# A change to a kernel

A Trainium2 kernel in Tile. Each change is traced through the code before it is run; then its result is given, and at the end why.

## The inputs

From the reference program:

~~~python
D_MODEL = 1024
BATCH = 1
SEQ = 512
DEPTH = 1
CHUNK = 64
N_HEADS = 16
N_KV_HEADS = 4
HEAD_DIM = 64
WINDOW = 128
WINDOW_CHUNKS = WINDOW // CHUNK
N_BUCKETS = 32
MAX_DISTANCE = 128
LRU_WIDTH = D_MODEL
LRU_BLOCKS = 16
LRU_BLOCK = LRU_WIDTH // LRU_BLOCKS
CONV_WIDTH = 4
LRU_C = 8.0
D_FF = 2816
RMS_EPS = 1e-6
Q_W = N_HEADS * HEAD_DIM
KV_W = N_KV_HEADS * HEAD_DIM
IN_W = Q_W + 2 * KV_W + 2 * LRU_WIDTH
N_BRANCHES = 2
NEG_INF = -1e30
kernel_name = "hybrid_rglru_swa_sink_macaron"
_drawn_inputs = setup_inputs
def setup_inputs(seed: int = 0) -> dict:
    key = jax.random.key(seed)
    ks = jax.random.split(key, 32)
    f32 = jnp.float32
    L, D = DEPTH, D_MODEL
    def nrm(k, shape, scale):
        return jax.random.normal(k, shape, f32) * scale
    def gain(k):
        return 1.0 + 0.05 * jax.random.normal(k, (L, D), f32)
    a0 = jax.random.uniform(ks[10], (L, LRU_WIDTH), f32, 0.9, 0.999)
    return {
        "x": jax.random.normal(ks[0], (BATCH, SEQ, D), f32),
        "ffn1_pre_g": gain(ks[1]),
        "ffn1_w1": nrm(ks[2], (L, D, D_FF), D ** -0.5),
        "ffn1_w3": nrm(ks[3], (L, D, D_FF), D ** -0.5),
        "ffn1_w2": nrm(ks[4], (L, D_FF, D), D_FF ** -0.5),
        "ffn1_post_g": gain(ks[5]),
        "mix_pre_g": gain(ks[6]),
        "w_in": nrm(ks[7], (L, D, IN_W), D ** -0.5),
        "conv_w": nrm(ks[8], (L, CONV_WIDTH, LRU_WIDTH), CONV_WIDTH ** -0.5),
        "conv_b": nrm(ks[9], (L, LRU_WIDTH), 0.02),
        "rg_a_w": nrm(ks[11], (L, LRU_BLOCKS, LRU_BLOCK, LRU_BLOCK), LRU_BLOCK ** -0.5),
        "rg_a_b": nrm(ks[12], (L, LRU_WIDTH), 0.1),
        "rg_x_w": nrm(ks[13], (L, LRU_BLOCKS, LRU_BLOCK, LRU_BLOCK), LRU_BLOCK ** -0.5),
        "rg_x_b": nrm(ks[14], (L, LRU_WIDTH), 0.1),
        "lru_lambda": jnp.log(a0) - jnp.log1p(-a0),
        "w_lru_out": nrm(ks[15], (L, LRU_WIDTH, D), LRU_WIDTH ** -0.5),
        "attn_sinks": nrm(ks[16], (L, N_HEADS), 0.5),
        "rel_bias": nrm(ks[17], (N_BUCKETS, N_HEADS), 0.5),
        "w_attn_out": nrm(ks[18], (L, Q_W, D), Q_W ** -0.5),
        "w_gate": nrm(ks[19], (L, D, N_BRANCHES * D), D ** -0.5),
        "b_gate": nrm(ks[20], (L, N_BRANCHES * D), 0.1),
        "w_o": nrm(ks[21], (L, D, D), D ** -0.5),
        "mix_post_g": gain(ks[22]),
        "ffn2_pre_g": gain(ks[23]),
        "ffn2_w1": nrm(ks[24], (L, D, D_FF), D ** -0.5),
        "ffn2_w3": nrm(ks[25], (L, D, D_FF), D ** -0.5),
        "ffn2_w2": nrm(ks[26], (L, D_FF, D), D_FF ** -0.5),
        "ffn2_post_g": gain(ks[27]),
    }
def setup_inputs(seed=0):
    import zlib
    import numpy as np
    out = dict(_drawn_inputs(seed))
    spreads = {}
    factors = {'rg_a_b': 3.773, 'attn_sinks': 8.0, 'ffn2_post_g': 3.935}
    for name, (base, spread) in spreads.items():
        noise = np.random.default_rng([zlib.crc32(name.encode()), seed]).standard_normal(out[name].shape)
        drawn = base * np.exp(spread * noise) if base else spread * noise
        out[name] = __import__('jax').numpy.asarray(drawn.astype(out[name].dtype))
    for name, factor in factors.items():
        out[name] = (out[name] * factor).astype(out[name].dtype)
    return out
~~~

## The kernel

This version passes the check below.

~~~python
from contextlib import ExitStack
import numpy as np
import concourse.bass as bass
import concourse.tile as tile
from concourse import mybir
from concourse._compat import with_exitstack
from concourse.masks import make_identity
F32 = mybir.dt.float32
F32R = mybir.dt.float32r
AF = mybir.ActivationFunctionType
ALU = mybir.AluOpType
P = 128
SEQ = 512
D = 1024
KT = D // P
D_FF = 2816
FT = D_FF // P
NT = SEQ // P
N_HEADS = 16
N_KV = 4
HD = 64
N_BUCKETS = 32
EPS = 1e-6
NEG = -1e30
NREL = 383
V_CW, V_CB, V_BA, V_BX, V_LAM, V_BG, V_G1, V_SINK, V_N = 0, 32, 40, 48, 56, 64, 80, 88, 104
def _onehot():
    oh = np.zeros((N_BUCKETS, NREL + 1), np.float32)
    for c in range(NREL):
        rel = c - 255
        n = abs(rel)
        if n < 8:
            b = n
        else:
            b = 8
            while b < 15 and n * n >= 64 << (b - 7):
                b += 1
        oh[b + (16 if rel > 0 else 0), c] = 1.0
    return oh
@with_exitstack
def hybrid_layer(ctx: ExitStack, tc: tile.TileContext, a: dict, out: bass.AP):
    nc = tc.nc
    act, dve, pool, pe, sp = nc.scalar, nc.vector, nc.gpsimd, nc.tensor, nc.sync
    cp = ctx.enter_context(tc.tile_pool(name="cp", bufs=1))
    sm = ctx.enter_context(tc.tile_pool(name="sm", bufs=4))
    sb = ctx.enter_context(tc.tile_pool(name="sb", bufs=NSLOT))
    pp = ctx.enter_context(tc.tile_pool(name="pp", bufs=8, space=bass.MemoryType.PSUM))
    uid = [0]
    def slot(shape, dt=F32, name="s"):
        uid[0] += 1
        return sb.tile(shape, dt, tag="slot", name=f"{name}_{uid[0]}")
    def bank(name="ps"):
        uid[0] += 1
        return pp.tile([P, 512], F32, tag="ps", name=f"{name}_{uid[0]}")
    def small(w, name="m", bufs=4):
        uid[0] += 1
        return sm.tile([P, w], F32, tag=f"sm{w}", name=f"{name}_{uid[0]}", bufs={1: 11, 4: 12}.get(w, bufs))
    def f32(ap):
        return ap.bitcast(F32)
    ident = cp.tile([P, P], F32, name="ident")
    vec = cp.tile([P, V_N], F32, name="vec")
    chalf = cp.tile([P, KT], F32, name="chalf")
    cneg = cp.tile([P, KT], F32, name="cneg")
    bhalf = cp.tile([P, 4 * KT + 8], F32, name="bhalf")
    bxh = cp.tile([P, 2, KT], F32, name="bxh")
    cp.tile([P, 176], F32, name="gap")
    sm.tile([P, 256], F32, name="gap2", bufs=1)
    uT = cp.tile([P, 2, KT, SEQ], F32R, name="uT")
    h = {}
    h_scr = tc.dram_tile([NT, P, D], F32, name="h_scr")
    def h_load(src):
        for t in range(NT):
            h[t] = slot([P, D], name="h")
            sp.dma_start(out=h[t], in_=src[t])
    order = []
    def want(name, n):
        order.extend((name, i) for i in range(n))
    paired = set()
    def want_ffn(na, nb, n):
        for i in range(n):
            order.extend([(na, i), (nb, i)])
        for i in range(n, FT, 2):
            paired.update(range(len(order), len(order) + 4))
            order.extend([(na, i), (na, i + 1), (nb, i), (nb, i + 1)])
    want_ffn("w1a", "w3a", NC1)
    want("w2a", FT)
    order += [("xr", i) for i in range(8)]
    order += [("wg", i) for i in range(8)]
    order += [("wk", 0), ("wk", 1), ("wv", 0), ("wv", 1)]
    order += [("wq", 0), ("wq", 1)]
    order += [("xg", i) for i in range(8)]
    att_units = [("lru", 0), ("wq", 2), ("wq", 3), ("lru", 1), ("wq", 4), ("wq", 5), ("lru", 2), ("lru", 3)]
    att_units += [("wq", 6), ("lru", 4), ("wq", 7), ("lru", 5), ("lru", 6), ("lru", 7)]
    att_units += [("wg", i) for i in range(8, 16)]
    order += att_units
    order += [("wao", i) for i in range(8)]
    want("wo", 8)
    want_ffn("w1b", "w3b", NC2)
    want("w2b", FT)
    st = {"dma": 0, "split": 0, "get": 0}
    raws, pairs = {}, {}
    loaded = set()
    def dma_one(k):
        if k not in loaded:
            nm, i = order[k]
            raws[k] = slot([P, D], name=f"raw_{nm}{i}")
            sp.dma_start(out=raws[k], in_=a[nm][i * P : (i + 1) * P, :])
            loaded.add(k)
    def dma_to(n):
        while st["dma"] < min(n, len(order)):
            dma_one(st["dma"])
            st["dma"] += 1
    def split_to(n):
        while st["split"] < min(n, len(order)) and st["split"] not in paired:
            k = st["split"]
            dma_to(k + 1)
            r = raws.pop(k)
            hi = slot([P, D], F32R, name="whi")
            lo = slot([P, D], F32R, name="wlo")
            act.activation(hi, r, AF.Copy)
            dve.tensor_tensor(out=lo, in0=r, in1=f32(hi), op=ALU.subtract)
            pairs[k] = (hi, lo)
            st["split"] += 1
    def get(nm, i, ahead=2, rawahead=3):
        k = st["get"]
        assert order[k] == (nm, i), (order[k], nm, i)
        dma_to(k + 1 + ahead)
        split_to(k + 1 + ahead)
        dma_to(st["split"] + rawahead)
        st["get"] += 1
        return pairs.pop(k)
    due = []
    now = [0]
    def later(n, fn, rank=1):
        uid[0] += 1
        due.append((now[0] + n, rank, uid[0], fn))
    def point(flush=False):
        now[0] += 1
        while True:
            first = min((d[0] for d in due), default=None)
            if first is None or (first > now[0] and not flush):
                return
            item = min(d for d in due if d[0] == first) if flush else min((d for d in due if d[0] <= now[0]), key=lambda d: d[1:])
            due.remove(item)
            item[3]()
    def split2(hi, lo, src):
        act.activation(hi, src, AF.Copy)
        dve.tensor_tensor(out=lo, in0=src, in1=f32(hi), op=ALU.subtract)
    def mm_feat(ps, w, c0=0, c1=SEQ, xh=None, xl=None):
        wh, wl = w
        for k in range(KT):
            s = slice(k * P, (k + 1) * P)
            h_ = uT[:, 0, k, c0:c1] if xh is None else xh[k][:, c0:c1]
            l_ = uT[:, 1, k, c0:c1] if xl is None else xl[k][:, c0:c1]
            pe.matmul(ps[:, c0:c1], wh[:, s], h_, start=k == 0, stop=False)
            pe.matmul(ps[:, c0:c1], wl[:, s], h_, start=False, stop=False)
            pe.matmul(ps[:, c0:c1], wh[:, s], l_, start=False, stop=k == KT - 1)
            if c1 - c0 == SEQ and k % 4 == 3:
                point()
    def unit(nm, i, **kw):
        w = get(nm, i)
        ps = bank("f")
        mm_feat(ps, w, **kw)
        return ps
    def mm_tok(acc, x, t, w, first, last, ns=(0, 1)):
        wh, wl = w
        c = slice(t * P, (t + 1) * P)
        for n in ns:
            s = slice(n * 512, (n + 1) * 512)
            pe.matmul(acc[n], x[:, 0, c], wh[:, s], start=first, stop=False)
            pe.matmul(acc[n], x[:, 0, c], wl[:, s], start=False, stop=False)
            pe.matmul(acc[n], x[:, 1, c], wh[:, s], start=False, stop=last)
    def rstd_of(ssq, scale=1.0, during=lambda q: None):
        n = ssq.shape[-1]
        w = 1 if n == 2 else n
        v, q, r, e, r2 = (small(w, x) for x in ("v", "q", "r", "e", "r2"))
        if n == 2:
            dve.tensor_scalar(out=v, in0=ssq[:, 0:1], scalar1=ssq[:, 1:2], scalar2=D * EPS, op0=ALU.add, op1=ALU.add)
        else:
            dve.tensor_scalar(out=v, in0=ssq, scalar1=D * EPS, scalar2=None, op0=ALU.add)
        act.activation(q, v, AF.Sqrt)
        during(q)
        dve.reciprocal(r, q)
        if w == 1:
            dve.scalar_tensor_tensor(out=e, in0=r, scalar=v, in1=r, op0=ALU.mult, op1=ALU.mult)
        else:
            dve.tensor_tensor(out=e, in0=r, in1=r, op=ALU.mult)
            dve.tensor_tensor(out=e, in0=e, in1=v, op=ALU.mult)
        s = scale * D**0.5
        dve.tensor_scalar(out=e, in0=e, scalar1=-0.5 * s, scalar2=1.5 * s, op0=ALU.mult, op1=ALU.add)
        dve.tensor_tensor(out=r2, in0=r, in1=e, op=ALU.mult)
        return r2
    def bcast(name):
        t = slot([P, D], name=f"bc_{name}")
        src = a[name]
        pool.dma_start(out=t, in_=bass.AP(tensor=src.tensor, offset=src.offset, ap=[[0, P], [1, D]]))
        return t
    def post_norm(acc, t, gpost, scale, dst, after=None):
        ss = small(2, "ss")
        fg = slot([P, D], name="fg")
        junk = slot([P, D], name="junk")
        cs = [slice(n * 512, (n + 1) * 512) for n in range(2)]
        for n, c in enumerate(cs):
            act.activation(junk[:, c], acc[n], AF.Square, accum_out=ss[:, n : n + 1])
        dve.tensor_tensor(out=fg[:, cs[0]], in0=acc[0], in1=gpost[:, cs[0]], op=ALU.mult)
        r = rstd_of(ss, scale, lambda q: dve.tensor_tensor(out=fg[:, cs[1]], in0=acc[1], in1=gpost[:, cs[1]], op=ALU.mult))
        for n in range(2):
            c = slice(n * 512, (n + 1) * 512)
            dve.scalar_tensor_tensor(out=dst[:, c], in0=fg[:, c], scalar=r, in1=h[t][:, c], op0=ALU.mult, op1=ALU.add)
            if after:
                after(n, c)
    def norms(acc, t, gpost, scale, gpre, spill):
        hg = slot([P, D], name="hg")
        junk = slot([P, D], name="junk")
        ss = small(2, "ss")
        def half(n, c):
            act.activation(junk[:, c], h[t][:, c], AF.Square, accum_out=ss[:, n : n + 1])
            dve.tensor_tensor(out=hg[:, c], in0=h[t][:, c], in1=gpre[:, c], op=ALU.mult)
        post_norm(acc, t, gpost, scale, h[t], half)
        if spill:
            sp.dma_start(out=h_scr[t], in_=h.pop(t))
        r = rstd_of(ss)
        dve.tensor_scalar(out=hg[:, :512], in0=hg[:, :512], scalar1=r, scalar2=None, op0=ALU.mult)
        act.activation(hg[:, 512:], hg[:, 512:], AF.Copy, scale=r)
        return hg
    def transpose_mm(hg):
        banks = []
        for half in range(2):
            ps = bank("tr")
            for k in range(4):
                kk = half * 4 + k
                pe.transpose(ps[:, k * P : (k + 1) * P], hg[:, kk * P : (kk + 1) * P], ident)
            banks.append(ps)
        return banks
    def transpose_out(banks, t, xf=None):
        c = slice(t * P, (t + 1) * P)
        for half, ps in enumerate(banks):
            ks = slice(half * 4, half * 4 + 4)
            v = ps.rearrange("p (k c) -> p k c", k=4)
            act.activation(uT[:, 0, ks, c], v, AF.Copy)
            dve.tensor_tensor(out=uT[:, 1, ks, c], in0=v, in1=f32(uT[:, 0, ks, c]), op=ALU.subtract)
        if xf:
            transpose_xf(banks, t, xf)
    def transpose_xf(banks, t, xf):
        for half, ps in enumerate(banks):
            v = ps.rearrange("p (k c) -> p k c", k=4)
            act.activation(xf[half, t // 2][:, :, (t % 2) * P : (t % 2 + 1) * P], v, AF.Copy)
    def tok_gemm(nm, xs, n, R, gpost_name, scale, gpre_name, first, x_to=None, xf=None, spill=False):
        F = n - R
        acc = {}
        w = {}
        def accs(t):
            if t not in acc:
                acc[t] = [bank("acc"), bank("acc")]
            return acc[t]
        pre = min(2, F)
        x_to = x_to or (lambda k: None)
        for k in range(pre):
            x_to(k + 1)
            w[k] = get(nm, k, ahead=pre - k + 1)
        if pre:
            for tt in ((0, 1), (2, 3)):
                for k in range(pre):
                    for t in tt:
                        mm_tok(accs(t), xs[k], t, w[k], k == 0, False)
                        if t % 2:
                            point()
        for k in range(pre, F):
            x_to(k + 2)
            w[k] = get(nm, k, ahead=2 + (R - 2) * (k + 1) // F)
            for t in range(NT):
                mm_tok(accs(t), xs[k], t, w[k], k == 0, False)
                if t % 2:
                    point()
        point(True)
        for k in range(F, n):
            x_to(k + 1)
            w[k] = get(nm, k, ahead=max(0, n - 1 - k), rawahead=2)
        gpost = bcast(gpost_name)
        gpre = bcast(gpre_name) if gpre_name else None
        us, trs = {}, {}
        split_to(st["get"] + len(first))
        dma_to(st["split"] + 2)
        for t in range(NT):
            for ns in ((0,), (1,)):
                for k in range(F, n):
                    mm_tok(accs(t), xs[k], t, w[k], k == 0, k == n - 1, ns)
            if not gpre_name:
                o = slot([P, D], name="o")
                def store(nn, c, t=t, o=o):
                    sp.dma_start(out=out[t * P : (t + 1) * P, c], in_=o[:, c])
                post_norm(acc[t], t, gpost, scale, o, store)
                continue
            if t == NT - 1:
                break
            if t >= 1:
                trs[t - 1] = transpose_mm(us[t - 1])
            if t == NT - 2:
                transpose_out(trs[t - 1], t - 1)
            us[t] = norms(acc[t], t, gpost, scale, gpre, spill)
            if t == NT - 2 and xf:
                transpose_xf(trs[t - 1], t - 1, xf)
            elif t == 1:
                transpose_out(trs[t - 1], t - 1, xf)
        if not gpre_name:
            return
        t = NT - 1
        ws, bs = [], []
        for i, key in enumerate(first):
            ws.append(get(*key, ahead=len(first) - 1 - i, rawahead=2))
            bs.append(bank("f"))
            if i == len(first) - 1:
                trs[t] = transpose_mm(us[t])
                transpose_out(trs[t], t)
                if xf:
                    transpose_xf(trs[t - 1], t - 1, xf)
                    transpose_xf(trs[t], t, xf)
            mm_feat(bs[i], ws[i], 0, 256)
            if i == 0:
                trs[t - 1] = transpose_mm(us[t - 1])
                us[t] = norms(acc[t], t, gpost, scale, gpre, spill)
                transpose_out(trs[t - 1], t - 1)
        get_ahead()
        for w_, b in zip(ws, bs):
            mm_feat(b, w_, 256, 512)
        return bs
    def get_ahead():
        split_to(st["get"] + 2)
        dma_to(st["split"] + 3)
    def silu_mul(ps1, ps3, R=None):
        t = slot([P, 2, SEQ], name="sw")
        if R is None:
            act.activation(t[:, 0, :], ps1, AF.Silu)
            dve.tensor_tensor(out=t[:, 1, :], in0=ps3, in1=t[:, 0, :], op=ALU.mult)
        else:
            dve.tensor_tensor(out=t[:, 0, :], in0=ps1, in1=R, op=ALU.mult)
            dve.tensor_tensor(out=t[:, 1, :], in0=ps3, in1=R, op=ALU.mult)
            act.activation(t[:, 0, :], t[:, 0, :], AF.Silu)
            dve.tensor_tensor(out=t[:, 1, :], in0=t[:, 1, :], in1=t[:, 0, :], op=ALU.mult)
        return t[:, 1, :]
    class Hidden:
        def __init__(self):
            self.f, self.t, self.done = [], {}, 0
        def to(self, n):
            while self.done < min(n, len(self.f)):
                hT = slot([P, 2, SEQ], F32R, name="hT")
                split2(hT[:, 0, :], hT[:, 1, :], self.f[self.done])
                self.f[self.done] = None
                self.t[self.done] = hT
                self.done += 1
        def __getitem__(self, k):
            return self.t[k]
    QH = 4 * P
    def mm_s(wa, x, ps, more=False):
        wh, wl = wa
        for k in range(4):
            s = slice(k * P, (k + 1) * P)
            xh, xl = x(0, k), x(1, k)
            first = k == 0 and not more
            pe.matmul(ps, wh[:, s], xh, start=first, stop=False, skip_group_check=True)
            pe.matmul(ps, wl[:, s], xh, start=False, stop=False, skip_group_check=True)
            pe.matmul(ps, wh[:, s], xl, start=False, stop=k == 3, skip_group_check=True)
        point()
    class Pairs:
        def __init__(self, na, nb, f0, X, hid):
            self.jobs = [(nm, f) for f in range(f0, FT, 2) for nm in (na, nb)]
            self.na, self.X, self.hid = na, X, hid
            self.k0 = order.index((na, f0))
            self.w, self.c1, self.ready = {}, {}, set()
        def raws(self, m):
            k = self.k0 + 2 * len(self.jobs)
            dma_to(min(self.k0 + 2 * m + 2, k) + max(0, m + 1 - len(self.jobs)))
        def prep(self, m, i, eng=None):
            if m >= len(self.jobs) or (m, i) in self.ready:
                return
            self.ready.add((m, i))
            k = self.k0 + 2 * m
            if i == 0:
                if k not in loaded or k + 1 not in loaded:
                    self.raws(m)
                s12, s34 = slot([P, 2 * QH], name="S12"), slot([P, 2 * QH], name="S34")
                self.w[m] = {"r": (raws.pop(k), raws.pop(k + 1)), "s": (s12, s34)}
            W = self.w[m]
            (ra, rb), (s12, s34) = W["r"], W["s"]
            a11, a12, a21, a22 = ra[:, :QH], ra[:, QH:], rb[:, :QH], rb[:, QH:]
            def both(src, w=2 * QH):
                hi = slot([P, w], F32R, name="whi")
                lo = slot([P, w], F32R, name="wlo")
                split2(hi, lo, src)
                return hi, lo
            def halves(p, a, b):
                W[a] = p[0][:, :QH], p[1][:, :QH]
                W[b] = p[0][:, QH:], p[1][:, QH:]
            if i == 0:
                e = eng or pool
                e.tensor_tensor(out=s12[:, :QH], in0=a21, in1=a22, op=ALU.add)
                e.tensor_tensor(out=s12[:, QH:], in0=s12[:, :QH], in1=a11, op=ALU.subtract)
                e.tensor_tensor(out=s34[:, QH:], in0=a12, in1=s12[:, QH:], op=ALU.subtract)
                e.tensor_tensor(out=s34[:, :QH], in0=a11, in1=a21, op=ALU.subtract)
            elif i == 1:
                halves(both(ra), "a11", "a12")
            elif i == 2:
                halves(both(s12), "s1", "s2")
            elif i == 3:
                halves(both(s34), "s3", "s4")
            elif i == 4:
                t = slot([P, 2, QH], F32R, name="w22")
                split2(t[:, 0, :], t[:, 1, :], a22)
                W["a22"] = t[:, 0, :], t[:, 1, :]
                del W["r"], W["s"]
        def run(self, tail, hooks={}):
            X = self.X
            assert st["get"] == st["split"] == self.k0, (st, self.k0)
            st["get"] = st["split"] = self.k0 + 2 * len(self.jobs)
            last = lambda: None
            for n, (nm, f) in enumerate(self.jobs):
                W = self.w.pop(n)
                first = nm == self.na
                tmp = slot([P, 4, 256], name="ct")
                q1, q5, u, v = (tmp[:, i, :] for i in range(4))
                c = slot([P, 2, SEQ], name="cc")
                if first:
                    self.c1[f] = c
                bu, bx, bc = (bank("c")[:, :256] for _ in range(3))
                at = lambda i: [f() for f in hooks.get((n, i), ())]
                mm_s(W["a11"], X["b11"], bu)
                act.activation(q1, bu, AF.Copy)
                at(1)
                mm_s(W["s1"], X["t1"], bx)
                act.activation(q5, bx, AF.Copy)
                at(2)
                last()
                self.prep(n + 1, 1)
                mm_s(W["s2"], X["t2"], bu, True)
                del W["s1"], W["s2"]
                act.activation(u, bu, AF.Copy)
                at(3)
                if n == len(self.jobs) - 1:
                    tail()
                self.prep(n + 1, 2)
                def c11():
                    mm_s(W["a12"], X["b21"], bc)
                    del W["a11"], W["a12"]
                    dve.tensor_tensor(out=c[:, 0, :256], in0=bc, in1=q1, op=ALU.add)
                if n < len(self.jobs) - 1:
                    c11()
                mm_s(W["s4"], X["b22"], bx, True)
                dve.tensor_tensor(out=c[:, 0, 256:], in0=bx, in1=u, op=ALU.add)
                self.prep(n + 1, 3)
                mm_s(W["s3"], X["t3"], bu, True)
                del W["s3"], W["s4"]
                act.activation(v, bu, AF.Copy)
                dve.tensor_tensor(out=c[:, 1, 256:], in0=v, in1=q5, op=ALU.add)
                if n == len(self.jobs) - 1:
                    c11()
                if not first:
                    c1 = self.c1[f]
                    dve.tensor_tensor(out=c1[:, 0, :], in0=c1[:, 0, :], in1=c[:, 0, :], op=ALU.mult)
                    dve.tensor_tensor(out=c1[:, 1, 256:], in0=c1[:, 1, 256:], in1=c[:, 1, 256:], op=ALU.mult)
                self.prep(n + 1, 4)
                self.prep(n + 2, 0)
                self.raws(n + 3)
                def last(W=W, bu=bu, c=c, f=f, first=first):
                    mm_s(W.pop("a22"), X["t4"], bu, True)
                    if first:
                        act.activation(c[:, 1, :256], bu, AF.Silu)
                        act.activation(c[:, 0, :], c[:, 0, :], AF.Silu)
                        act.activation(c[:, 1, 256:], c[:, 1, 256:], AF.Silu)
                    else:
                        c1 = self.c1.pop(f)
                        dve.tensor_tensor(out=c1[:, 1, :256], in0=bu, in1=c1[:, 1, :256], op=ALU.mult)
                        self.hid.f += [c1[:, 0, :], c1[:, 1, :]]
            last()
    NS = 3
    raw3 = [slot([P, D], name="raw_first") for _ in range(NS)]
    pair3 = [(slot([P, D], F32R, name="whi"), slot([P, D], F32R, name="wlo")) for _ in range(NS)]
    st["dma"] = st["split"] = st["get"] = NS
    xts = [slot([P, 2, SEQ], name="xt") for _ in range(KT // 2)]
    def load_x(k, q=sp):
        q.dma_start(out=xts[k // 2][:, k % 2, :], in_=a["xT"][k * P : (k + 1) * P, :])
    def load_w(u, kp):
        nm, i = order[u]
        c = slice(kp * 2 * P, (kp + 1) * 2 * P)
        sp.dma_start(out=raw3[u][:, c], in_=a[nm][i * P : (i + 1) * P, c])
    warm = slot([P, 512], F32R, name="warm")
    dve.memset(f32(warm), 0.0)
    psw = bank("w")
    for _ in range(WARM):
        pe.matmul(psw, warm[:, :P], warm, start=True, stop=True)
    load_x(0, act)
    tiny = small(4, "tiny")
    dve.memset(tiny, 1.0)
    act.activation(tiny, tiny, AF.Sqrt)
    sp.dma_start(out=vec, in_=a["vec"])
    for kp in range(KT // 2):
        load_w(0, kp)
        if kp:
            load_x(2 * kp)
        load_w(1, kp)
        load_w(2, kp)
        load_x(2 * kp + 1)
    dma_to(NS + 2)
    h_load([a["x"][t * P : (t + 1) * P, :] for t in range(NT)])
    hid, X1 = Hidden(), {}
    pairs_a = Pairs("w1a", "w3a", NC1, X1, hid)
    dma_one(pairs_a.k0)
    dma_one(pairs_a.k0 + 1)
    make_identity(nc, ident)
    ones = slot([P, P], name="ones")
    pool.memset(ones, 1.0)
    oh = slot([N_BUCKETS, NREL + 1 + N_HEADS], name="oh")
    pool.dma_start(out=oh[:, : NREL + 1], in_=a["onehot"])
    pool.dma_start(out=oh[:, NREL + 1 :], in_=a["rel_bias"])
    ps = [bank("f") for _ in range(NS)]
    def split_first(u, kp):
        c = slice(kp * 2 * P, (kp + 1) * 2 * P)
        hi, lo = pair3[u]
        split2(hi[:, c], lo[:, c], raw3[u][:, c])
    for k in range(KT):
        if k % 2 == 0:
            split_first(0, k // 2)
        g = vec[:, V_G1 + k : V_G1 + k + 1]
        xk = xts[k // 2][:, k % 2, :]
        act.activation(uT[:, 0, k, :], xk, AF.Copy, scale=g)
        dve.scalar_tensor_tensor(out=uT[:, 1, k, :], in0=xk, scalar=g, in1=f32(uT[:, 0, k, :]), op0=ALU.mult, op1=ALU.subtract)
        if k % 2 == 0:
            split_first(1, k // 2)
            split_first(2, k // 2)
        s_ = slice(k * P, (k + 1) * P)
        for (hi, lo), p_ in zip(pair3, ps):
            pe.matmul(p_, hi[:, s_], uT[:, 0, k, :], start=k == 0, stop=False)
            pe.matmul(p_, lo[:, s_], uT[:, 0, k, :], start=False, stop=False)
            pe.matmul(p_, hi[:, s_], uT[:, 1, k, :], start=False, stop=k == KT - 1)
    del raw3, pair3, hi, lo
    split_to(NS + 2)
    s4 = small(NT, "s4")
    for t in range(NT):
        junk = slot([P, D], name="junk")
        act.activation(junk, h[t], AF.Square, accum_out=s4[:, t : t + 1])
    r = rstd_of(s4, during=lambda q: act.activation(tiny, q, AF.Silu))
    dgs = slot([P, NT, P], name="dgs")
    for t in range(NT):
        dve.tensor_scalar(out=dgs[:, t, :], in0=ident, scalar1=r[:, t : t + 1], scalar2=None, op0=ALU.mult)
    pairs_a.prep(0, 0, dve)
    ps.append(unit("w3a", 1))
    pse = bank("e")
    pe.matmul(pse[:N_HEADS, : NREL + 1], oh[:, NREL + 1 :], oh[:, : NREL + 1], start=True, stop=True)
    erow = slot([N_HEADS, NREL + 1], name="erow")
    act.activation(erow, pse[:N_HEADS, : NREL + 1], AF.Copy)
    scr = tc.dram_tile([N_HEADS, P, NREL], F32, name="bias_scr")
    ev = erow[:, :NREL]
    pool.dma_start(out=scr, in_=bass.AP(tensor=ev.tensor, offset=ev.offset, ap=[ev.ap[0], [0, P], ev.ap[1]]))
    Rb = slot([P, SEQ], name="Rb")
    psr = bank("r")
    for t in range(NT):
        pe.matmul(psr[:, t * P : (t + 1) * P], ones, dgs[:, t, :], start=True, stop=True)
    act.activation(Rb, psr, AF.Copy)
    pairs_a.prep(0, 1)
    hid.f += [silu_mul(ps[0], ps[1], Rb), silu_mul(ps[2], ps[3], Rb)]
    pairs_a.prep(0, 2)
    later(1, lambda: pairs_a.prep(0, 3))
    later(2, lambda: pairs_a.prep(0, 4))
    def softplus():
        lam = vec[:, V_LAM : V_LAM + KT]
        z = [small(KT, "z", 5) for _ in range(5)]
        act.activation(z[0], lam, AF.Abs)
        act.activation(z[1], z[0], AF.Exp, scale=-1.0)
        dve.tensor_scalar(out=z[2], in0=z[1], scalar1=2.0, scalar2=None, op0=ALU.add)
        dve.reciprocal(z[2], z[2])
        dve.tensor_tensor(out=z[1], in0=z[1], in1=z[2], op=ALU.mult)
        dve.tensor_tensor(out=z[2], in0=z[1], in1=z[1], op=ALU.mult)
        dve.tensor_scalar(out=z[3], in0=z[2], scalar1=1.0 / 17, scalar2=1.0 / 15, op0=ALU.mult, op1=ALU.add)
        for c in (13, 11, 9, 7, 5, 3, 1):
            dve.tensor_tensor(out=z[3], in0=z[3], in1=z[2], op=ALU.mult)
            dve.tensor_scalar(out=z[3], in0=z[3], scalar1=1.0 / c, scalar2=None, op0=ALU.add)
        dve.tensor_tensor(out=z[3], in0=z[3], in1=z[1], op=ALU.mult)
        dve.tensor_scalar(out=z[4], in0=lam, scalar1=-1.0, scalar2=0.0, op0=ALU.mult, op1=ALU.max)
        dve.scalar_tensor_tensor(out=z[3], in0=z[3], scalar=2.0, in1=z[4], op0=ALU.mult, op1=ALU.add)
        dve.tensor_scalar(out=chalf, in0=z[3], scalar1=2.0, scalar2=None, op0=ALU.mult)
        dve.tensor_scalar(out=cneg, in0=z[3], scalar1=-4.0, scalar2=None, op0=ALU.mult)
        dve.tensor_scalar(out=bhalf, in0=vec[:, V_BA : V_BG + 16], scalar1=0.5, scalar2=None, op0=ALU.mult)
        for par in range(2):
            for r0 in (0, 64):
                dve.tensor_scalar(
                    out=bxh[r0 : r0 + 64, par, :], in0=vec[64 * par : 64 * par + 64, V_BX : V_BX + KT],
                    scalar1=0.5, scalar2=None, op0=ALU.mult)
    def swiglu_units(na, nb, f0, f1, hid, R=None):
        for f in range(f0, f1):
            p1, p3 = unit(na, f), unit(nb, f)
            later(1, lambda p1=p1, p3=p3: hid.f.append(silu_mul(p1, p3, R)))
    def uview(hh, th):
        return lambda e, k: uT[:, e, 4 * hh + k, th * 256 : th * 256 + 256]
    def pair_view(p):
        return lambda e, k: p[e][:, k, :]
    def sums(xf):
        t = [slot([P, 4, 256], name="T") for _ in range(4)]
        pool.tensor_tensor(out=t[2], in0=xf[1, 1], in1=xf[0, 1], op=ALU.subtract)
        dve.tensor_tensor(out=t[0], in0=xf[0, 1], in1=xf[0, 0], op=ALU.subtract)
        dve.tensor_tensor(out=t[1], in0=xf[1, 1], in1=t[0], op=ALU.subtract)
        dve.tensor_tensor(out=t[3], in0=xf[1, 0], in1=t[1], op=ALU.subtract)
        return t
    def to_slots(src):
        p = slot([P, 4, 256], F32R, name="Xh"), slot([P, 4, 256], F32R, name="Xl")
        split2(p[0], p[1], src)
        return pair_view(p)
    def to_uT(src, hh, th):
        v = [uT[:, e, 4 * hh : 4 * hh + 4, th * 256 : th * 256 + 256] for e in range(2)]
        split2(v[0], v[1], src)
        return uview(hh, th)
    xn, tn = {(hh, th): slot([P, 4, 256], name="xn") for hh in range(2) for th in range(2)}, []
    def norm_x(k):
        for th in range(2):
            c = slice(th * 256, th * 256 + 256)
            dve.scalar_tensor_tensor(
                out=xn[k // 4, th][:, k % 4, :], in0=xts[k // 2][:, k % 2, c],
                scalar=vec[:, V_G1 + k : V_G1 + k + 1], in1=Rb[:, c], op0=ALU.mult, op1=ALU.mult)
    for k in range(KT):
        later(2 + k // 2, lambda k=k: norm_x(k))
    later(6, lambda: xts.clear())
    later(6, lambda: tn.extend(sums(xn)))
    later(7, lambda: X1.update(b11=to_slots(xn[0, 0])))
    later(9, lambda: X1.update(t1=to_slots(tn[0])))
    later(11, lambda: X1.update(t2=to_slots(tn[1])))
    end = 2 * 2 * (NC1 - 2)
    for i, at_ in enumerate((end - 5, end - 2, end - 1)):
        later(at_, lambda i=i: pairs_a.prep(1, i))
    swiglu_units("w1a", "w3a", 2, NC1, hid, Rb)
    point(True)
    X1["b21"] = to_uT(xn[1, 0], 1, 0)
    late = {
        (0, 1): [lambda: X1.update(b22=to_uT(xn[1, 1], 1, 1))],
        (0, 2): [lambda: X1.update(t3=to_uT(tn[2], 0, 1))],
        (0, 3): [lambda: X1.update(t4=to_uT(tn[3], 0, 0)), tn.clear, xn.clear],
    }
    def w2_ahead():
        hid.to(1)
        split_to(st["split"] + 1)
        hid.to(2)
        split_to(st["split"] + 1)
    pairs_a.run(w2_ahead, late)
    X1 = pairs_a = late = None
    later(10, softplus)
    bs = tok_gemm("w2a", hid, FT, RF, "ffn1_post_g", 0.5, "mix_pre_g", [("xr", i) for i in range(4)], hid.to, spill=True)
    hid = None
    def rg_load():
        r = slot([P, KT, P], name="rgraw")
        for nm, cs in (("rg_a_w", (0, 64)), ("rg_x_w", (64, 0))):
            v = a[nm].rearrange("(i two) p q -> two p i q", two=2)
            for par, c in enumerate(cs):
                pool.dma_start(out=r[64 * par : 64 * par + 64, :, c : c + 64], in_=v[par])
        hi = slot([P, KT, P], F32R, name="rghi")
        lo = slot([P, KT, P], F32R, name="rglo")
        act.activation(hi, r, AF.Copy)
        dve.tensor_tensor(out=lo, in0=r, in1=f32(hi), op=ALU.subtract)
        return hi, lo
    rgw = rg_load()
    def vcol(base, i):
        return vec[:, base + i : base + i + 1]
    def hcol(base, i):
        return bhalf[:, base - V_BA + i : base - V_BA + i + 1]
    def conv(ps, i):
        s0 = slot([P, 2, SEQ], name="xc_t")
        lru[i] = s0
        xc = s0[:, 0, :]
        act.activation(xc, ps, AF.Identity, scale=vcol(V_CW, 24 + i), bias=vcol(V_CB, i))
        for sh in (1, 2, 3):
            dve.scalar_tensor_tensor(
                out=xc[:, sh:], in0=ps[:, : SEQ - sh], scalar=vcol(V_CW, 8 * (3 - sh) + i),
                in1=xc[:, sh:], op0=ALU.mult, op1=ALU.add)
    def rg_gates(i):
        s0 = lru[i]
        s1 = slot([P, 2, SEQ], name="ig_e")
        lru[i] = (s0, s1)
        xs = slot([P, 2, SEQ], F32R, name="xcs")
        xc, t, ig = s0[:, 0, :], s0[:, 1, :], s1[:, 0, :]
        split2(xs[:, 0, :], xs[:, 1, :], xc)
        def products():
            ps = bank("r"), bank("i")
            for n, (w, x) in enumerate(((0, 0), (1, 0), (0, 1))):
                for p_, r_ in zip(ps, (slice(0, 64), slice(64, P))):
                    pe.matmul(p_, rgw[w][r_, i, :], xs[r_, x, :], start=n == 0, stop=n == 2)
            def gates():
                lo_, up = slice(0, 64), slice(64, P)
                for p_, r_ in zip(ps, (lo_, up)):
                    act.activation(t[r_], p_[r_], AF.Tanh, scale=0.5, bias=hcol(V_BA, i)[r_])
                for par, (p_, r_, o_) in enumerate(((ps[0], up, lo_), (ps[1], lo_, up))):
                    act.activation(ig[o_], p_[r_], AF.Tanh, scale=0.5, bias=bxh[r_, par, i : i + 1])
                dve.scalar_tensor_tensor(out=ig, in0=ig, scalar=1.0, in1=xc, op0=ALU.add, op1=ALU.mult)
            later(1, gates, 2)
        later(RG_LAG, products)
    def rg_decay(i):
        s0, s1 = lru[i]
        t, ig, e = s0[:, 1, :], s1[:, 0, :], s1[:, 1, :]
        act.activation(e, t, AF.Exp, scale=cneg[:, i : i + 1], bias=cneg[:, i : i + 1])
        act.activation(t, t, AF.Tanh, scale=chalf[:, i : i + 1], bias=chalf[:, i : i + 1])
        def factors():
            dve.scalar_tensor_tensor(out=ig, in0=e, scalar=1.0, in1=ig, op0=ALU.add, op1=ALU.mult)
            dve.scalar_tensor_tensor(out=e, in0=e, scalar=1.0, in1=t, op0=ALU.add, op1=ALU.mult)
            dve.tensor_scalar(out=e, in0=e, scalar1=-1.0, scalar2=1.0, op0=ALU.mult, op1=ALU.add)
        later(1, factors, 3)
    def rg_scan(i):
        s0, s1 = lru[i]
        t, ig, a_ = s0[:, 1, :], s1[:, 0, :], s1[:, 1, :]
        act.activation(t, t, AF.Sqrt, scale=0.25)
        def scan():
            dve.tensor_tensor(out=ig, in0=t, in1=ig, op=ALU.mult)
            dve.tensor_tensor_scan(t, a_, ig, 0.0, op0=ALU.mult, op1=ALU.add)
            lru[i] = s0
        later(SCAN_LAG[i], scan, 3)
    lru = {}
    for i, p in enumerate(CONV_AT):
        later(p, lambda i=i: conv(xr_ps[i], i))
    for i, p in enumerate(RG_AT):
        later(p, lambda i=i: rg_gates(i))
    for i in range(8):
        later(DECAY_AT[i], lambda i=i: rg_decay(i), 3)
        later(SCAN_AT[i], lambda i=i: rg_scan(i), 3)
    xr_ps = dict(enumerate(bs))
    for i in range(4, 8):
        xr_ps[i] = unit("xr", i)
    gz = {}
    def gate_out(i, ps):
        if i % 2 == 0:
            gz[i // 2] = slot([P, 2, SEQ], name="g")
        act.activation(gz[i // 2][:, i % 2, :], ps, AF.Tanh, scale=0.5, bias=hcol(V_BG, i))
    for i in range(8):
        ps = unit("wg", i)
        later(1, lambda i=i, ps=ps: gate_out(i, ps))
    KS = {}
    def k_out(i, ps):
        ks = {r0: slot([P, 2, SEQ], F32R, name="KS") for r0 in (0, 64)}
        for r0, k_ in ks.items():
            act.activation(k_[0:64, 0, :], ps[r0 : r0 + 64, :], AF.Copy)
            act.activation(k_[64:128, 0, :], ps[r0 : r0 + 64, :], AF.Copy)
        for r0, k_ in ks.items():
            dve.tensor_tensor(out=k_[r0 : r0 + 64, 1, :], in0=ps[r0 : r0 + 64, :], in1=f32(k_[r0 : r0 + 64, 0, :]), op=ALU.subtract)
        for r0, k_ in ks.items():
            o0 = 64 - r0
            act.activation(k_[o0 : o0 + 64, 1, :], f32(k_[r0 : r0 + 64, 1, :]), AF.Copy)
            KS[2 * i + r0 // 64] = k_
    for i in range(2):
        ps = unit("wk", i)
        later(1, lambda i=i, ps=ps: k_out(i, ps))
    wv = [get("wv", i) for i in range(2)]
    V2 = [slot([P, 2, N_KV, 2, HD], F32R, name="V") for _ in range(2)]
    def v_out(t, o):
        v = o.rearrange("p (g d) -> p g d", g=N_KV)
        split2(V2[t // 2][:, t % 2, :, 0, :], V2[t // 2][:, t % 2, :, 1, :], v)
    for t in range(NT):
        ps = bank("v")
        c = slice(t * P, (t + 1) * P)
        o = ps[:, :256]
        for k in range(KT):
            wh, wl = wv[k // 4]
            s = slice((k % 4) * 256, (k % 4 + 1) * 256)
            pe.matmul(o, uT[:, 0, k, c], wh[:, s], start=k == 0, stop=False)
            pe.matmul(o, uT[:, 0, k, c], wl[:, s], start=False, stop=False)
            pe.matmul(o, uT[:, 1, k, c], wh[:, s], start=False, stop=k == KT - 1)
        later(1, lambda t=t, o=o: v_out(t, o))
        point()
    QS = {}
    def q_out(i, ps):
        q_ = slot([P, 2, SEQ], F32R, name="QS")
        sc = HD ** -0.5
        for j, r0 in ((0, 0), (1, 64)):
            act.activation(q_[0:64, j, :], ps[r0 : r0 + 64, :], AF.Copy, scale=sc)
        for j, r0 in ((0, 0), (1, 64)):
            dve.scalar_tensor_tensor(out=q_[64:128, j, :], in0=ps[r0 : r0 + 64, :], scalar=sc, in1=f32(q_[0:64, j, :]), op0=ALU.mult, op1=ALU.subtract)
        QS[i] = q_
    for i in range(2):
        ps = unit("wq", i)
        later(1, lambda i=i, ps=ps: q_out(i, ps))
    ys = []
    def y_out(i, ps):
        t = slot([P, 2, SEQ], name="ge")
        act.activation(t[:, 0, :], ps, AF.Gelu_apprx_tanh)
        dve.tensor_tensor(out=t[:, 1, :], in0=t[:, 0, :], in1=lru.pop(i)[:, 1, :], op=ALU.mult)
        y = slot([P, 2, SEQ], F32R, name="y")
        split2(y[:, 0, :], y[:, 1, :], t[:, 1, :])
        ys.append(y)
    for i in range(8):
        ps = unit("xg", i)
        later(1, lambda i=i, ps=ps: y_out(i, ps))
    def ya_out(i, ps):
        m = gz[i // 2][:, i % 2, :]
        dve.scalar_tensor_tensor(out=m, in0=m, scalar=1.0, in1=ps, op0=ALU.add, op1=ALU.mult)
    BT, OH, OL, at = {}, {}, {}, {}
    def bias_load(g):
        BT[g] = slot([P, 4, 256], name="BT")
        for hh in range(4):
            s = scr[4 * g + hh]
            pool.dma_start(out=BT[g][:, hh, :], in_=bass.AP(tensor=s.tensor, offset=s.offset + 127, ap=[[NREL - 1, P], [1, 256]]))
        pool.memset(BT[g][0:64, :, 192:256], NEG)
        pool.memset(BT[g][64:128, :, 0:64], NEG)
    def att_s(g, j):
        n = 256 if j else 128
        k0 = (j - 1) * P if j else 0
        b0 = 256 - n
        pt = slot([P, 4, 256], name="P")
        m, ng, d, es = (small(4, x) for x in ("m", "ng", "d", "es"))
        sk = vec[:, V_SINK + 4 * g : V_SINK + 4 * g + 4]
        pss = []
        for hp in range(2):
            ps = bank("s")
            for hh in range(2):
                x = 2 * hp + hh
                o = ps[:, hh * 256 : hh * 256 + n]
                lq = QS[2 * g + x // 2][:, x % 2, j * P : (j + 1) * P]
                pe.matmul(o, lq, KS[g][:, 0, k0 : k0 + n], start=True, stop=False)
                pe.matmul(o, lq, KS[g][:, 1, k0 : k0 + n], start=False, stop=True)
            pss.append(ps)
        def scores():
            for x in range(4):
                dve.tensor_tensor_reduce(
                    out=pt[:, x, b0:256], in0=pss[x // 2][:, (x % 2) * 256 : (x % 2) * 256 + n], in1=BT[g][:, x, b0:256],
                    scale=1.0, scalar=sk[:, x : x + 1], op0=ALU.add, op1=ALU.max, accum_out=m[:, x : x + 1])
            dve.tensor_scalar(out=ng, in0=m, scalar1=-1.0, scalar2=None, op0=ALU.mult)
            dve.tensor_tensor(out=es, in0=sk, in1=m, op=ALU.subtract)
        def exps():
            for x in range(4):
                act.activation(pt[:, x, b0:256], pt[:, x, b0:256], AF.Exp, bias=ng[:, x : x + 1], accum_out=d[:, x : x + 1])
            act.activation(es, es, AF.Exp)
        def factors():
            dve.tensor_tensor(out=d, in0=d, in1=es, op=ALU.add)
            dve.reciprocal(d, d)
            for x in range(4):
                pool.tensor_scalar(out=pt[:, x, b0:256], in0=pt[:, x, b0:256], scalar1=d[:, x : x + 1], scalar2=None, op0=ALU.mult)
            at[(g, j)] = pt
        later(ATT_LAG[0], scores, 0)
        later(ATT_LAG[0], exps, 2)
        later(ATT_LAG[1], factors, 3)
        later(ATT_LAG[2], lambda: att_t(g, j))
    def att_t(g, j):
        pt = at.pop((g, j))
        kts = (0, 1) if j else (1,)
        PH = slot([P, 2, 512], F32R, name="PH")
        PL = slot([P, 2, 512], F32R, name="PL")
        pss = [bank("pt") for _ in kts]
        for ps, kt in zip(pss, kts):
            for x in range(4):
                pe.transpose(ps[:, x * P : (x + 1) * P], pt[:, x, kt * P : (kt + 1) * P], ident)
        def out():
            for ps, kt in zip(pss, kts):
                split2(PH[:, kt, :], PL[:, kt, :], ps)
        later(ATT_LAG[3], out)
        later(ATT_LAG[4], lambda: att_o(g, j, PH, PL, kts))
    def att_o(g, j, PH, PL, kts):
        if j == 0:
            OH[g] = slot([P, 2, SEQ], F32R, name="OH")
            OL[g] = slot([P, 2, SEQ], F32R, name="OL")
        ps = bank("o")
        for kt in kts:
            tk = j - 1 + kt
            v = V2[tk // 2][:, tk % 2, g, :, :]
            pe.matmul(ps, v, PH[:, kt, :], start=kt == kts[0], stop=False)
            pe.matmul(ps, v, PL[:, kt, :], start=False, stop=kt == 1)
        cq = slice(j * P, (j + 1) * P)
        def out():
            both = slot([P, 768], name="o")
            lo = both[0:64, :512]
            if j % 2:
                dve.tensor_copy(lo, ps[64:128, :])
            else:
                act.activation(lo, ps[64:128, :], AF.Copy)
            o = both[:, 512:].rearrange("p (a q) -> p a q", a=2)
            hi_, lo_ = (x.rearrange("p (pr par q) -> p pr par q", pr=2, par=2) for x in (ps[0:64, :], lo))
            for par, r0 in ((0, 0), (1, 64)):
                dve.tensor_tensor(out=o[r0 : r0 + 64, :, :], in0=hi_[:, :, par, :], in1=lo_[:, :, par, :], op=ALU.add)
            later(1, lambda: split(o))
        def split(o):
            act.activation(OH[g][:, :, cq], o, AF.Copy)
            pool.tensor_tensor(out=OL[g][:, :, cq], in0=o, in1=f32(OH[g][:, :, cq]), op=ALU.subtract)
        later(ATT_LAG[5], out)
    steps = [(g, j) for g in range(N_KV) for j in range(4)]
    def emit_step(n):
        g, j = steps[n]
        if j == 0 and g + 1 < N_KV:
            bias_load(g + 1)
        att_s(g, j)
    w_lru = get("lru", 0)
    point(True)
    bias_load(0)
    for n in range(len(steps)):
        later(1 + int(n * ATT_STEP) + (n >= 4), lambda n=n: emit_step(n))
    for nm, i in att_units:
        if nm == "lru":
            w = get(nm, i) if i else w_lru
            ps = bank("f")
            mm_feat(ps, w, xh=[y[:, 0, :] for y in ys], xl=[y[:, 1, :] for y in ys])
            later(1, lambda i=i, ps=ps: ya_out(i, ps))
            if i == 7:
                ys.clear()
            continue
        ps = unit(nm, i)
        if nm == "wq":
            later(1, lambda i=i, ps=ps: q_out(i, ps))
        else:
            later(1, lambda i=i, ps=ps: gate_out(i, ps))
    w = get("wao", 0)
    point(True)
    xh = [OH[k // 2][:, k % 2, :] for k in range(KT)]
    xl = [OL[k // 2][:, k % 2, :] for k in range(KT)]
    mg = []
    def mg_out(i, ps):
        t = gz[4 + i // 2][:, i % 2, :]
        dve.scalar_tensor_tensor(out=t, in0=t, scalar=1.0, in1=ps, op0=ALU.add, op1=ALU.mult)
        dve.tensor_tensor(out=t, in0=t, in1=gz[i // 2][:, i % 2, :], op=ALU.add)
        m = slot([P, 2, SEQ], F32R, name="mg")
        act.activation(m[:, 0, :], t, AF.Copy, scale=0.5)
        dve.scalar_tensor_tensor(out=m[:, 1, :], in0=t, scalar=0.5, in1=f32(m[:, 0, :]), op0=ALU.mult, op1=ALU.subtract)
        mg.append(m)
    for i in range(8):
        if i:
            w = get("wao", i)
        ps = bank("f")
        mm_feat(ps, w, xh=xh, xl=xl)
        later(1, lambda i=i, ps=ps: mg_out(i, ps))
    del xh, xl, OH, OL, KS, QS, BT
    h_load([h_scr[t] for t in range(NT)])
    xf = {(hh, th): slot([P, 4, 256], name="xf") for hh in range(2) for th in range(2)}
    bs = tok_gemm("wo", mg, KT, RO, "mix_post_g", 1.0, "ffn2_pre_g", [("w1b", 0), ("w3b", 0), ("w1b", 1), ("w3b", 1)], xf=xf)
    hid = Hidden()
    X2, tn = {"b11": uview(0, 0), "b21": uview(1, 0), "b22": uview(1, 1)}, []
    later(1, lambda: hid.f.append(silu_mul(bs[0], bs[1])))
    later(2, lambda: hid.f.append(silu_mul(bs[2], bs[3])))
    later(1, lambda: tn.extend(sums(xf)))
    later(2, lambda: xf.clear())
    for i in range(3):
        later(2 + i, lambda i=i: X2.update({f"t{i + 1}": to_slots(tn[i])}))
    pairs_b = Pairs("w1b", "w3b", NC2, X2, hid)
    end = 2 * 2 * (NC2 - 2)
    for i, at_ in enumerate((end - 7, end - 4, end - 3, end - 2, end - 1)):
        later(at_, lambda i=i: pairs_b.prep(0, i))
    later(end, lambda: pairs_b.prep(1, 0))
    swiglu_units("w1b", "w3b", 2, NC2, hid)
    point(True)
    X2["t4"] = to_uT(tn[3], 0, 1)
    tn.clear()
    pairs_b.run(w2_ahead)
    X2 = pairs_b = None
    tok_gemm("w2b", hid, FT, RF, "ffn2_post_g", 0.5, None, [], hid.to)
CONV_AT = (0, 1, 2, 4, 5, 6, 8, 10)
RG_AT = (7, 11, 13, 15, 17, 19, 21, 23)
WARM = 9
ATT_STEP = 2.2
ATT_LAG = (1, 1, 4, 1, 3, 1)
RG_LAG = 2
DECAY_AT = (11, 15, 17, 19, 21, 23, 25, 27)
SCAN_AT = (29, 29, 30, 30, 31, 31, 32, 32)
SCAN_LAG = (1, 2, 2, 3, 3, 4, 4, 5)
NSLOT = 42
RF = 7
RO = 6
NC1 = 6
NC2 = 4
def _cols(w):
    k, f = w.shape
    return np.ascontiguousarray(w.reshape(k // P, P, f // P, P).transpose(2, 1, 0, 3)).reshape(-1, k)
def _chan(v):
    return v.reshape(-1, P).T
def kernel(**inputs):
    import concourse.bacc as _bacc
    from concourse.bass_utils import run_bass_kernel_spmd as _run
    i = {k: np.asarray(v) for k, v in inputs.items()}
    x = i["x"].reshape(SEQ, D)
    w_in = i["w_in"][0]
    wv = w_in[:, 1280:1536].reshape(2, 4, P, 256).transpose(0, 2, 1, 3).reshape(2 * P, D)
    vec = np.concatenate(
        [
            _chan(i["conv_w"][0]), _chan(i["conv_b"][0]), _chan(i["rg_a_b"][0]), _chan(i["rg_x_b"][0]),
            _chan(i["lru_lambda"][0]), _chan(i["b_gate"][0]), _chan(i["ffn1_pre_g"][0]),
            np.broadcast_to(i["attn_sinks"][0], (P, N_HEADS)),
        ],
        axis=1,
    )
    host = {
        "x": x, "xT": x.T, "vec": vec, "onehot": _onehot(), "rel_bias": i["rel_bias"],
        "w1a": _cols(i["ffn1_w1"][0]), "w3a": _cols(i["ffn1_w3"][0]), "w2a": i["ffn1_w2"][0],
        "wq": _cols(w_in[:, :1024]), "wk": _cols(w_in[:, 1024:1280]), "wv": wv,
        "xr": _cols(w_in[:, 1536:2560]), "xg": _cols(w_in[:, 2560:]),
        "rg_a_w": i["rg_a_w"][0], "rg_x_w": i["rg_x_w"][0],
        "lru": _cols(i["w_lru_out"][0]), "wao": _cols(i["w_attn_out"][0]), "wg": _cols(i["w_gate"][0]),
        "wo": i["w_o"][0],
        "w1b": _cols(i["ffn2_w1"][0]), "w3b": _cols(i["ffn2_w3"][0]), "w2b": i["ffn2_w2"][0],
        "ffn1_post_g": i["ffn1_post_g"][0], "mix_pre_g": i["mix_pre_g"][0], "mix_post_g": i["mix_post_g"][0],
        "ffn2_pre_g": i["ffn2_pre_g"][0], "ffn2_post_g": i["ffn2_post_g"][0],
    }
    nc = _bacc.Bacc("TRN2", target_bir_lowering=False, num_devices=1)
    arrays, aps = {}, {}
    for name, v in host.items():
        v = np.ascontiguousarray(v)
        arrays[f"in_{name}_dram"] = v
        aps[name] = nc.dram_tensor(f"in_{name}_dram", v.shape, mybir.dt.from_np(v.dtype), kind="ExternalInput").ap()
    out = nc.dram_tensor("out_0_dram", (SEQ, D), F32, kind="ExternalOutput").ap()
    with tile.TileContext(nc) as tc:
        with tc.manual_schedule():
            hybrid_layer(tc, aps, out)
    r = _run(nc, [arrays], core_ids=[0])
    return r.results[0]["out_0_dram"].reshape(1, SEQ, D)
~~~

## The check

Each version is built for the chip and then run in the instruction-level simulator with its race detector on. The run must end, and the outputs must be finite and agree with the reference within bounds. A version can fail by a data race, a semaphore race, a deadlock, NaN or inf, wrong values, a read of memory that it has not written, or a refusal by the build. The simulator fills memory that was never written with NaN and refuses most reads of bytes that still belong to an earlier tile. Tile gives a tile its slot at its first write; tiles of one tag take their slots in the order in which the code first writes them, while other ready work may be reordered; a deadlock over slots is found when the kernel is built. The race detector takes semaphore waits and drains, with what follows from them, as order. Queue order serves between TensorE's matmuls and transposes, except in the row-tile case below; on another engine it does not order a compute instruction's write after an earlier compute instruction's read, whatever the distance. It also counts as data races, when nothing orders them, two engines on one PSUM bank and 32-partition quadrant, reads included; two matmuls from different row tiles of one tiling mode into one bank and quadrant; and two Pool instructions in which different Q7 cores both read or both write the same 16 partitions, the cores being counted from each operand's start partition. A wait on an engine's compute instruction covers its earlier compute instructions. Most reads of SBUF or PSUM bytes last written under another tensor's name are refused, padding included.

## Change 1, to the kernel above

~~~diff
--- before.py
+++ after.py
@@ -487,10 +487,10 @@
     psw = bank("w")
     for _ in range(WARM):
         pe.matmul(psw, warm[:, :P], warm, start=True, stop=True)
-    load_x(0, act)
     tiny = small(4, "tiny")
     dve.memset(tiny, 1.0)
     act.activation(tiny, tiny, AF.Sqrt)
+    load_x(0, act)
     sp.dma_start(out=vec, in_=a["vec"])
     for kp in range(KT // 2):
         load_w(0, kp)
@@ -675,19 +675,27 @@
         xc, t, ig = s0[:, 0, :], s0[:, 1, :], s1[:, 0, :]
         split2(xs[:, 0, :], xs[:, 1, :], xc)
         def products():
-            ps = bank("r"), bank("i")
-            for n, (w, x) in enumerate(((0, 0), (1, 0), (0, 1))):
-                for p_, r_ in zip(ps, (slice(0, 64), slice(64, P))):
-                    pe.matmul(p_, rgw[w][r_, i, :], xs[r_, x, :], start=n == 0, stop=n == 2)
-            def gates():
-                lo_, up = slice(0, 64), slice(64, P)
-                for p_, r_ in zip(ps, (lo_, up)):
-                    act.activation(t[r_], p_[r_], AF.Tanh, scale=0.5, bias=hcol(V_BA, i)[r_])
-                for par, (p_, r_, o_) in enumerate(((ps[0], up, lo_), (ps[1], lo_, up))):
-                    act.activation(ig[o_], p_[r_], AF.Tanh, scale=0.5, bias=bxh[r_, par, i : i + 1])
-                dve.scalar_tensor_tensor(out=ig, in0=ig, scalar=1.0, in1=xc, op0=ALU.add, op1=ALU.mult)
-            later(1, gates, 2)
-        later(RG_LAG, products)
+            for p in rg_wait:
+                p["ps"] = bank("r"), bank("i")
+            for p in rg_wait:
+                for n, (w, x) in enumerate(((0, 0), (1, 0), (0, 1))):
+                    for p_, r_ in zip(p["ps"], (slice(0, 64), slice(64, P))):
+                        pe.matmul(p_, rgw[w][r_, p["i"], :], p["xs"][r_, x, :], start=n == 0, stop=n == 2)
+                later(1, p["gates"], 2)
+            rg_wait.clear()
+        def gates():
+            lo_, up = slice(0, 64), slice(64, P)
+            ps = me["ps"]
+            for p_, r_ in zip(ps, (lo_, up)):
+                act.activation(t[r_], p_[r_], AF.Tanh, scale=0.5, bias=hcol(V_BA, i)[r_])
+            for par, (p_, r_, o_) in enumerate(((ps[0], up, lo_), (ps[1], lo_, up))):
+                act.activation(ig[o_], p_[r_], AF.Tanh, scale=0.5, bias=bxh[r_, par, i : i + 1])
+            dve.scalar_tensor_tensor(out=ig, in0=ig, scalar=1.0, in1=xc, op0=ALU.add, op1=ALU.mult)
+        me = {"i": i, "xs": xs, "gates": gates}
+        rg_wait.append(me)
+        if i % 2:
+            later(RG_LAG, products)
+    rg_wait = []
     def rg_decay(i):
         s0, s1 = lru[i]
         t, ig, e = s0[:, 1, :], s1[:, 0, :], s1[:, 1, :]
@@ -945,7 +953,7 @@
 ATT_STEP = 2.2
 ATT_LAG = (1, 1, 4, 1, 3, 1)
 RG_LAG = 2
-DECAY_AT = (11, 15, 17, 19, 21, 23, 25, 27)
+DECAY_AT = (15, 16, 19, 20, 23, 24, 27, 28)
 SCAN_AT = (29, 29, 30, 30, 31, 31, 32, 32)
 SCAN_LAG = (1, 2, 2, 3, 3, 4, 4, 5)
 NSLOT = 42
~~~

### Trace

1. The diff, hunk by hunk.
 - Hunk 1 moves `load_x(0, act)`, the DMA that first writes `xts[0]` (tag "slot"), below the memset and Sqrt on `tiny`.
 - Hunk 2 turns the per-`i` `products` into one that serves a list `rg_wait`. It takes two PSUM banks per entry (tag "ps"), reads `xs` (tag "slot") and queues each entry's `gates`. Only odd `i` schedules `products`.
 - Hunk 3 changes `DECAY_AT` to (15, 16, 19, 20, 23, 24, 27, 28). This alters when `e` and `t` are rewritten.

2. Hunk 1: does the order of first writes in tag "slot" change? Before, it was `warm`, then `xts[0]`, then `raw3[0]`. `tiny` comes from `small(4, ...)`, another tag, and `vec` lies in `cp`. After the move the order is still `warm`, `xts[0]`, `raw3[0]`. The DMA is issued from ACT, a legal HWDGE issuer, and the first reader is `act.activation(uT[:, 0, k, :], xk, ...)`. That reader depends on the same tile's write, so Tile gives it the DMA wait. `load_x(1)` writes the other half, `[:, 1, :]`. The move only issues the load later.

3. Names in hunk 2. `rg_wait = []` is bound after the def but before any `later` item fires, so the closure finds it. `me` is local to each `rg_gates` call, and `gates` reads its own `me["ps"]`, `i`, `t`, `ig` and `xc`. In `products` the loop variable `p` is local, and `p["i"]` and `p["xs"]` replace the closed-over ones. `later(1, p["gates"], 2)` evaluates the function at once, so there is no late binding. `me["ps"]` is set before `gates` is queued.

4. Running the schedule by points, counted from the definitions: each full unit makes two points. `xr` 4 to 7 take points 1 to 8, wg0 9-10, wg1 11-12, wg2 13-14, wg4 17-18, wg6 21-22 and wk0 25-26. `rg_gates(0)` at 7 leaves one entry. `rg_gates(1)` at 11 queues `products` for 13.

5. At point 13 `rg_gates(2)` is due too. Both have rank 1, and the choice is `min(..., key=lambda d: d[1:])`, so the lower uid goes first. `rg_gates(2)` was registered at definition time and precedes `products`. The list therefore holds entries 0, 1 and 2, so this "pair" takes six banks.
 The same happens later. At 17 `rg_gates(4)` joins entry 3. At 21 entry 6 joins entry 5. At 25 only entry 7 remains. Every entry is served once, since `rg_wait.clear()` ends each call and each odd `i` queues a call.

6. Do six banks at point 13 exceed the eight of tag "ps"?
 - The last xr bank was read by `conv(7)` at point 10, and wg0 by `gate_out(0)` at 11.
 - wg1's `gate_out` is registered after point 12, so its uid is above that of `products` and it comes afterwards in the code. wg1 is live.
 - wg2 is half accumulated and live.
 - The total is 2 + 6 = 8, exactly full.
 No further bank is first written before point 14. wg2's k = 4 to 7 go into its own bank, `gate_out(1)` follows still at point 13, and the three `gates` run at 14. wg3's bank is asked for after those. None of the six first writes waits for a reader standing behind it in the code, so no cycle closes.

7. The later trips. At 17: wg3, wg4 and four banks, six in all. At 21: wg5, wg6 and four. At 25: wg7, wk0 and two. All are below eight.

8. Data order at point 13: `split2` for entry 2 is emitted by `rg_gates(2)` before `products` reads `xs`, and the matmul's dependence on ACT and DVE is tracked per tile. `rgw` was written long before.

9. SBUF slots: `xs` 0, 1 and 2 are now live together at 13, where formerly at most two were. Around that point the live slots are about 8 `s0`, up to 3 `s1`, 3 `xs`, 2 `rgw`, 1 `gz`, three weight pairs (6) and 3 raws, some 26 of 42. The fullest part of this stretch, near point 25, has one `xs` as before, because `products` for 7 still runs at 23 + 2. There is room for the growth.

10. `me` holds `gates`, whose closure holds `me`, a Python cycle over the banks and `xs`. Could that keep the slots occupied? The printed code answers by example: `psw`, `pse` and `psr` stay bound in the function's frame, and the four-bank list `ps` stays bound through the first `tok_gemm`, which needs eight accumulators. Holding a name therefore cannot hold a bank. Release follows the accessors, and the last one here is `gates`.

11. Row tiles. Each entry's matmuls use rows 0:64 into `ps[0]` and rows 64:128 into `ps[1]`. The Trainium skill's PSUM page says different row tiles must not access one bank together. Twelve or more concurrent tiles still have one bank per row tile and entry, so no bank gets both. When a bank passes to another use, its new first write waits for the ACT reads of `gates`, which themselves waited for the matmuls. Each bank starts with `start=n == 0` and has one group only, so no group clears another's bits.

12. ACT and DVE in `gates`: the operands and partition slices are the old ones, and `ig` gets both halves (`o_` is 0:64 and 64:128) before the full-height `scalar_tensor_tensor`.

13. Hunk 3: does any decay precede its gates? Gates 0, 1 and 2 run at 14; 3 and 4 at 18; 5 and 6 at 22; 7 at 26. Decays run at 15, 16, 19, 20, 23, 24, 27 and 28, each later. `factors` follow one point on, the last at 29. Scans start at 29 for 0 and 1 (factors at 16 and 17) and at 32 for 7. The last `scan` runs at 37, while `y_out(0)` fires at 39. `point(True)` comes at about 52, after all of these, so no flush reorders them.

14. Weighing: the riskiest new access is the six-bank write at point 13, which fills PSUM exactly because entry 2 slips into the first batch. It is closed by `later(1, p["gates"], 2)` and `gate_out(1)` falling before wg3's bank is needed. No fault was found on the other paths. The forecast is that the version passes.

Verdict before the run: it passes the check (chance of passing: 88 in 100).

### Result

The version passed the check. It also gave the right result on a Trainium2 chip.

## Why change 1 passed

A near version read memory that it had not written, or went out of bounds:

~~~text
RuntimeError: Attempt to read data for sbuf tensor xc_t_615_3903 (id: 488) accessed memory that's potentially conflicting with
  - hT_476_3239 (line 51, id: 394)
~~~

From that version to this one:

~~~diff
--- before.py
+++ after.py
@@ -954,5 +954,5 @@
 ATT_LAG = (1, 1, 4, 1, 3, 1)
 RG_LAG = 2
-DECAY_AT = (11, 15, 17, 19, 21, 23, 25, 27)
+DECAY_AT = (15, 16, 19, 20, 23, 24, 27, 28)
 SCAN_AT = (29, 29, 30, 30, 31, 31, 32, 32)
 SCAN_LAG = (1, 2, 2, 3, 3, 4, 4, 5)
~~~

The place where this could most easily have broken is the order between `gates` and `rg_decay`. The pairing delays the first write of `t = s0[:, 1, :]`. `rg_gates(0)` at point 7 now only appends to `rg_wait`, `products` runs at 11 + 2 = 13, and `gates` for entries 0, 1 and 2 runs at 14. `rg_decay(0)` reads `t` in `act.activation(e, t, AF.Exp, ...)`, so it has to be emitted after those gates.

`DECAY_AT = (15, 16, 19, 20, 23, 24, 27, 28)` ensures that: gates fall at 14, 14, 14, 18, 18, 22, 22 and 26.

The near version differs only in keeping the old `DECAY_AT`. There, decay 0 at 11 comes three points before its gates, while the other old values, 15 to 27, still follow theirs. `conv` had written only the `xc` half, so the `t` half still held the slot's earlier tile. The message names exactly that: `xc_t_615` read over `hT_476`. It does not give `i`, but 0 is the only index out of order.

The deciding rule: Tile gives a read no dependency on a write emitted later, and, as the check says, most reads of bytes of an earlier tile are refused. In the passing kernel before the change, products 0 ran at 9 and gates at 10, ahead of 11.

The trace in hindsight. Step 13 decided it, setting every gate against its decay; the near run confirms that this order is what matters.

Step 11 is false in "Twelve or more concurrent tiles": the largest batch is three entries with two row tiles each, six banks and 18 matmuls. Its conclusion, one row tile per bank, stands.

The eight live banks of step 6 recount correctly: wg1, wg2 and six. The passing build settles that doubt, as well as the doubt in step 10 over names that stay bound. Step 9's 26 slots recount as 8 + 3 + 3 + 2 + 1 + 6 + 3.

To carry over. When a change batches or delays the work that first writes part of a tile, recompute the emission point of that write against every reader scheduled by a fixed table such as `DECAY_AT`, index by index.
